# Start phase: the value-weight tile is loaded in the middle of each group of modulation tiles, with row turns, splits and value matmuls reordered on ACT, DVE and PE

A Trainium2 kernel in raw Bass, reviewed for correctness before it was run.

## The reference

~~~python
import math
import jax, jax.numpy as jnp
from jax import lax
import numpy as np
D_MODEL = 2048
BATCH = 1
SEQ = 128
DEPTH = 1
DEC_BATCH = 1
DEC_SEQ = 512
PAST_LEN = 128
GRID_W = 64
D_RNN = 1024
RNN_BLOCKS = 8
RNN_BS = D_RNN // RNN_BLOCKS
CONV_W = 4
CONV_LEFT = 2
LRU_C = 8.0
N_HEADS = 8
HD = 64
VD = 2 * HD
QK_W = N_HEADS * 2 * HD
ATT_W = N_HEADS * VD
Q_BLOCK = 128
ROPE_BASE = 10000.0
ROPE_AXIS_DIM = HD // 2
N_EXPERTS = 16
D_EXPERT = 1024
EC_FACTOR = 2
EPS = 1e-6
IN_COLS = 2 * D_RNN + 2 * QK_W + ATT_W + 2 * D_MODEL
SPLITS = (D_RNN, 2 * D_RNN, 2 * D_RNN + QK_W, 2 * D_RNN + 2 * QK_W, 2 * D_RNN + 2 * QK_W + ATT_W)
kernel_name = 'hybrid_diffusion_rglru_diffattn_ec'
def rmsnorm(x, g):
    xf = x.astype(jnp.float32)
    r = xf * lax.rsqrt(jnp.mean(xf * xf, axis=-1, keepdims=True) + EPS)
    return (r * g.astype(jnp.float32)).astype(x.dtype)
def modulation(cvec, w_mod, b_mod):
    m = jax.nn.silu(cvec) @ w_mod + b_mod
    return m[..., None, :]
def centred_conv(x, w, b):
    n = x.shape[1]
    xp = jnp.pad(x, ((0, 0), (CONV_LEFT, CONV_W - 1 - CONV_LEFT), (0, 0)))
    out = xp[:, 0:n] * w[0]
    for tap in range(1, CONV_W):
        out = out + xp[:, tap:tap + n] * w[tap]
    return out + b
def block_diag(x, w, b):
    B, n, C = x.shape
    xb = x.reshape(B, n, RNN_BLOCKS, RNN_BS)
    y = jnp.einsum('bnki,kij->bnkj', xb, w.astype(x.dtype))
    return y.reshape(B, n, C) + b.astype(x.dtype)
def _lin_comb(left, right):
    a1, b1 = left
    a2, b2 = right
    return a1 * a2, a2 * b1 + b2
def rglru_bidir(xc, wr, br, wi, bi, lam, h0):
    xf = xc.astype(jnp.float32)
    ys = []
    finals = []
    for d, rev in ((0, False), (1, True)):
        r = jax.nn.sigmoid(block_diag(xf, wr[d], br[d]))
        i = jax.nn.sigmoid(block_diag(xf, wi[d], bi[d]))
        log_a = -LRU_C * r * jax.nn.softplus(-lam[d].astype(jnp.float32))
        a = jnp.exp(log_a)
        bterm = jnp.sqrt(-jnp.expm1(2.0 * log_a)) * (i * xf)
        ca, cb = lax.associative_scan(_lin_comb, (a, bterm), reverse=rev, axis=1)
        h = ca * h0[:, d, None, :].astype(jnp.float32) + cb
        ys.append(h)
        finals.append(h[:, 0] if rev else h[:, -1])
    y = ys[0] + ys[1]
    return y.astype(xc.dtype), jnp.stack(finals, axis=1)
def axial_rope(n):
    rows = n // GRID_W
    row = jnp.repeat(jnp.arange(rows), GRID_W).astype(jnp.float32)
    col = jnp.tile(jnp.arange(GRID_W), rows).astype(jnp.float32)
    inv = ROPE_BASE ** (-jnp.arange(0, ROPE_AXIS_DIM, 2, dtype=jnp.float32) / ROPE_AXIS_DIM)
    ang = jnp.concatenate([row[:, None] * inv, col[:, None] * inv], axis=-1)
    return jnp.cos(ang), jnp.sin(ang)
def apply_rope(x, cos, sin):
    cos = cos[None, :, None, None, :].astype(x.dtype)
    sin = sin[None, :, None, None, :].astype(x.dtype)
    x1 = x[..., :HD // 2]
    x2 = x[..., HD // 2:]
    return jnp.concatenate([x1 * cos - x2 * sin, x2 * cos + x1 * sin], axis=-1)
def diff_attn(q, k, v, lam):
    s = jnp.einsum('bqhcd,bkhcd->bhcqk', q, k).astype(jnp.float32) * (HD ** -0.5)
    p = jax.nn.softmax(s, axis=-1)
    pd = p[:, :, 0] - lam * p[:, :, 1]
    return jnp.einsum('bhqk,bkhd->bqhd', pd.astype(v.dtype), v)
def blocked_diff_attn(q, k, v, lam):
    B, n = q.shape[0], q.shape[1]
    nb = n // Q_BLOCK
    qb = q.reshape(B, nb, Q_BLOCK, N_HEADS, 2, HD).swapaxes(0, 1)
    ob = lax.map(lambda qi: diff_attn(qi, k, v, lam), qb)
    return ob.swapaxes(0, 1).reshape(B, n, N_HEADS, VD)
def token_mixer(h, lp, layer_idx, h0, ctx_k, ctx_v, rope):
    B, n, _ = h.shape
    proj = h @ lp['w_in']
    xr, gr, q, k, v, gates = jnp.split(proj, SPLITS, axis=-1)
    xc = centred_conv(xr, lp['conv_w'], lp['conv_b'])
    y, h_fin = rglru_bidir(xc, lp['lru_wr'], lp['lru_br'], lp['lru_wi'], lp['lru_bi'], lp['lru_lam'], h0)
    out_a = (y * jax.nn.gelu(gr)) @ lp['w_a_out']
    q = q.reshape(B, n, N_HEADS, 2, HD)
    k = k.reshape(B, n, N_HEADS, 2, HD)
    v = v.reshape(B, n, N_HEADS, VD)
    lam_init = 0.8 - 0.6 * math.exp(-0.3 * layer_idx)
    lam = (jnp.exp(jnp.sum(lp['lam_q1'].astype(jnp.float32) * lp['lam_k1'].astype(jnp.float32)))
           - jnp.exp(jnp.sum(lp['lam_q2'].astype(jnp.float32) * lp['lam_k2'].astype(jnp.float32)))
           + lam_init)
    if ctx_k is None:
        o = diff_attn(q, k, v, lam)
    else:
        q = apply_rope(q, *rope)
        k = apply_rope(k, *rope)
        k_all = jnp.concatenate([ctx_k.astype(k.dtype), k], axis=1)
        v_all = jnp.concatenate([ctx_v.astype(v.dtype), v], axis=1)
        o = blocked_diff_attn(q, k_all, v_all, lam)
    o = rmsnorm(o, lp['g_sub']) * (1.0 - lam_init)
    out_b = o.reshape(B, n, ATT_W) @ lp['w_b_out']
    ga, gb = jnp.split(jax.nn.sigmoid(gates), 2, axis=-1)
    out = (ga * out_a + gb * out_b) @ lp['w_o']
    return out, k.reshape(B, n, N_HEADS, 2 * HD), v, h_fin
def expert_choice_ffn(h, w_router, w_gate, w_up, w_down):
    B, n, D = h.shape
    cap = EC_FACTOR * n // N_EXPERTS
    aff = jax.nn.softmax((h @ w_router).astype(jnp.float32), axis=-1)
    vals, idx = lax.top_k(aff.swapaxes(1, 2), cap)
    xs = jax.vmap(lambda hb, ib: hb[ib])(h, idx)
    hid = jax.nn.silu(jnp.einsum('becd,edf->becf', xs, w_gate)) * jnp.einsum('becd,edf->becf', xs, w_up)
    ye = jnp.einsum('becf,efd->becd', hid, w_down) * vals[..., None].astype(h.dtype)
    return jax.vmap(lambda ib, yb: jnp.zeros((n, D), yb.dtype).at[ib.reshape(-1)].add(yb.reshape(-1, D)))(idx, ye)
def trunk_layer(x, mod, lp, layer_idx, h0, ctx_k, ctx_v, rope):
    sh1, sc1, g1, sh2, sc2, g2 = jnp.split(mod, 6, axis=-1)
    h = rmsnorm(x, lp['g_pre1']) * (1 + sc1) + sh1
    t, k, v, h_fin = token_mixer(h, lp, layer_idx, h0, ctx_k, ctx_v, rope)
    x = x + g1 * rmsnorm(t, lp['g_post1'])
    h = rmsnorm(x, lp['g_pre2']) * (1 + sc2) + sh2
    f = expert_choice_ffn(h, lp['w_router'], lp['w_e_gate'], lp['w_e_up'], lp['w_e_down'])
    x = x + g2 * rmsnorm(f, lp['g_post2'])
    return x, k, v, h_fin
def setup_inputs(seed: int = 0) -> dict:
    key = jax.random.key(seed)
    ks = jax.random.split(key, 40)
    f32 = jnp.float32
    def nrm(i, shape, scale):
        return jax.random.normal(ks[i], shape, f32) * scale
    u = jax.random.uniform(ks[39], (DEPTH, 2, D_RNN), f32, 0.9, 0.999)
    return {
        'x_prompt': nrm(0, (BATCH, SEQ, D_MODEL), 1.0),
        'x_sample': nrm(1, (DEC_BATCH, DEC_SEQ, D_MODEL), 1.0),
        'cache_k': nrm(2, (DEC_BATCH, DEPTH, PAST_LEN, N_HEADS, 2 * HD), 1.0),
        'cache_v': nrm(3, (DEC_BATCH, DEPTH, PAST_LEN, N_HEADS, VD), 1.0),
        'state_rnn': nrm(4, (DEC_BATCH, DEPTH, 2, D_RNN), 0.5),
        'c': nrm(5, (DEC_BATCH, D_MODEL), 1.0),
        'c_ctx': nrm(6, (D_MODEL,), 1.0),
        'w_mod': nrm(7, (DEPTH, D_MODEL, 6 * D_MODEL), 0.5 * D_MODEL ** -0.5),
        'b_mod': nrm(8, (DEPTH, 6 * D_MODEL), 0.01),
        'g_pre1': 1.0 + nrm(9, (DEPTH, D_MODEL), 0.05),
        'g_post1': 1.0 + nrm(10, (DEPTH, D_MODEL), 0.05),
        'g_pre2': 1.0 + nrm(11, (DEPTH, D_MODEL), 0.05),
        'g_post2': 1.0 + nrm(12, (DEPTH, D_MODEL), 0.05),
        'w_in': nrm(13, (DEPTH, D_MODEL, IN_COLS), D_MODEL ** -0.5),
        'conv_w': nrm(14, (DEPTH, CONV_W, D_RNN), 0.5),
        'conv_b': nrm(15, (DEPTH, D_RNN), 0.01),
        'lru_wr': nrm(16, (DEPTH, 2, RNN_BLOCKS, RNN_BS, RNN_BS), RNN_BS ** -0.5),
        'lru_br': nrm(17, (DEPTH, 2, D_RNN), 0.01),
        'lru_wi': nrm(18, (DEPTH, 2, RNN_BLOCKS, RNN_BS, RNN_BS), RNN_BS ** -0.5),
        'lru_bi': nrm(19, (DEPTH, 2, D_RNN), 0.01),
        'lru_lam': jnp.log(u) - jnp.log1p(-u),
        'lam_q1': nrm(20, (DEPTH, HD), 0.1),
        'lam_k1': nrm(21, (DEPTH, HD), 0.1),
        'lam_q2': nrm(22, (DEPTH, HD), 0.1),
        'lam_k2': nrm(23, (DEPTH, HD), 0.1),
        'g_sub': 1.0 + nrm(24, (DEPTH, VD), 0.05),
        'w_a_out': nrm(25, (DEPTH, D_RNN, D_MODEL), D_RNN ** -0.5),
        'w_b_out': nrm(26, (DEPTH, ATT_W, D_MODEL), ATT_W ** -0.5),
        'w_o': nrm(27, (DEPTH, D_MODEL, D_MODEL), D_MODEL ** -0.5),
        'w_router': nrm(28, (DEPTH, D_MODEL, N_EXPERTS), D_MODEL ** -0.5),
        'w_e_gate': nrm(29, (DEPTH, N_EXPERTS, D_MODEL, D_EXPERT), D_MODEL ** -0.5),
        'w_e_up': nrm(30, (DEPTH, N_EXPERTS, D_MODEL, D_EXPERT), D_MODEL ** -0.5),
        'w_e_down': nrm(31, (DEPTH, N_EXPERTS, D_EXPERT, D_MODEL), D_EXPERT ** -0.5),
    }
def reference(x_prompt, x_sample, cache_k, cache_v, state_rnn, c, c_ctx, w_mod, b_mod,
              g_pre1, g_post1, g_pre2, g_post2, w_in, conv_w, conv_b, lru_wr, lru_br,
              lru_wi, lru_bi, lru_lam, lam_q1, lam_k1, lam_q2, lam_k2, g_sub, w_a_out,
              w_b_out, w_o, w_router, w_e_gate, w_e_up, w_e_down):
    n_lat = x_sample.shape[1]
    rope = axial_rope(n_lat)
    B_ctx = x_prompt.shape[0]
    B_dec = x_sample.shape[0]
    L_past = cache_k.shape[2]
    xp = x_prompt
    xs = x_sample
    ks_out, vs_out, st_out = [], [], []
    for l in range(DEPTH):
        lp = {
            'g_pre1': g_pre1[l], 'g_post1': g_post1[l], 'g_pre2': g_pre2[l], 'g_post2': g_post2[l],
            'w_in': w_in[l], 'conv_w': conv_w[l], 'conv_b': conv_b[l],
            'lru_wr': lru_wr[l], 'lru_br': lru_br[l], 'lru_wi': lru_wi[l], 'lru_bi': lru_bi[l],
            'lru_lam': lru_lam[l], 'lam_q1': lam_q1[l], 'lam_k1': lam_k1[l],
            'lam_q2': lam_q2[l], 'lam_k2': lam_k2[l], 'g_sub': g_sub[l],
            'w_a_out': w_a_out[l], 'w_b_out': w_b_out[l], 'w_o': w_o[l],
            'w_router': w_router[l], 'w_e_gate': w_e_gate[l], 'w_e_up': w_e_up[l], 'w_e_down': w_e_down[l],
        }
        mod_ctx = modulation(c_ctx[None, :], w_mod[l], b_mod[l])
        h0_ctx = jnp.zeros((B_ctx, 2, D_RNN), jnp.float32)
        xp, k_c, v_c, h_c = trunk_layer(xp, mod_ctx, lp, l, h0_ctx, None, None, None)
        ks_out.append(k_c)
        vs_out.append(v_c)
        st_out.append(h_c.astype(state_rnn.dtype))
        mod_lat = modulation(c, w_mod[l], b_mod[l])
        ctx_k = cache_k[:, l].reshape(B_dec, L_past, N_HEADS, 2, HD)
        ctx_v = cache_v[:, l]
        xs, _, _, _ = trunk_layer(xs, mod_lat, lp, l, state_rnn[:, l], ctx_k, ctx_v, rope)
    new_cache_k = jnp.stack(ks_out, axis=1)
    new_cache_v = jnp.stack(vs_out, axis=1)
    new_state_rnn = jnp.stack(st_out, axis=1)
    return (xp, xs, new_cache_k, new_cache_v, new_state_rnn)
_drawn_inputs = setup_inputs
def setup_inputs(seed=0):
    import zlib
    import numpy as np
    out = dict(_drawn_inputs(seed))
    spreads = {}
    factors = {'g_post2': 4.088,
     'lru_br': 27.709,
     'lru_bi': 6.016,
     'lam_q1': 57.784,
     'lam_k1': 25.704,
     'lam_q2': 5.114,
     'lam_k2': 64.0,
     'g_sub': 3.523}
    for name, (base, spread) in spreads.items():
        noise = np.random.default_rng([zlib.crc32(name.encode()), seed]).standard_normal(out[name].shape)
        drawn = base * np.exp(spread * noise) if base else spread * noise
        out[name] = __import__('jax').numpy.asarray(drawn.astype(out[name].dtype))
    for name, factor in factors.items():
        out[name] = (out[name] * factor).astype(out[name].dtype)
    return out
~~~

## The kernel before

This version passed the check below.

Parts that the change does not touch are left out, as marked.

~~~python
from contextlib import ExitStack
import numpy as np
import concourse.bass as bass
from concourse import mybir
F32 = mybir.dt.float32
F32R = mybir.dt.float32r
U32 = mybir.dt.uint32
ALU = mybir.AluOpType
ACT = mybir.ActivationFunctionType
AX = mybir.AxisListType
P = 128
D = 2048
N_LAT, N_CTX = 512, 128
N_TOK = N_LAT + N_CTX
TT = N_TOK // P
HALF = N_TOK // 2
KT = D // P
D_RNN = 1024
NB = D_RNN // P
NH, HD = 8, 64
PAST = 128
NKEY = PAST + N_LAT
NE = 16
D_EXP = 1024
CAP_LAT, CAP_CTX = 2 * N_LAT // NE, 2 * N_CTX // NE
CAP = CAP_LAT + CAP_CTX
EPS = 1e-6
ATT_SCALE = HD ** -0.5
LAM_INIT = 0.2
GRID_W = 64
V_COL, GATE_COL = 4096, 5120
NRAW = 4
NHL = 2
INC = 32
NEH = 3
NSLOT = 8
UNITS = 24
QUADS = [8, 2, 8, 8, 4, 8, NE * 6]
Q_MOD, Q_V, Q_IN, Q_GATE, Q_AB, Q_O, Q_EXP = (sum(QUADS[:i]) for i in range(7))
CW, CB, BR, BI, LAM_, H0, NEG = 0, 4, 5, 7, 9, 11, 13
NPRM = 15
N_PAR = 13
PER_HEAD = 48
NMOD = 3
MOD_TILES = (3, 3, 3, 3, 2, 2, 0, 0)
MOD_FROM = [sum(MOD_TILES[:n]) for n in range(8)]
START = [x for h in range(4) for x in [("mod", m) for m in range(8 * h, 8 * h + 8)] + [("v", h)]]
MOD_AT = {m: i for i, (what, m) in enumerate(START) if what == "mod"}
V_AT = {m: i for i, (what, m) in enumerate(START) if what == "v"}
assert all(i % NRAW == m for m, i in V_AT.items()) and len(START) == (Q_V + 1) * NRAW
ORDER = (4, 2, 3, 0, 1)
XS_GROUPS = (slice(0, 6), slice(6, 12), slice(12, 16))
def rope_tables():
    pos = np.arange(N_LAT)
    row, col = (pos // GRID_W).astype(np.float32), (pos % GRID_W).astype(np.float32)
    axis = HD // 2
    inv = (np.float32(10000.0) ** (-np.arange(0, axis, 2, dtype=np.float32) / np.float32(axis))).astype(np.float32)
    ang = np.concatenate([row[:, None] * inv, col[:, None] * inv], axis=-1).astype(np.float32)
    f = np.arange(P) % (HD // 2)
    sign = np.where(np.arange(P) % HD < HD // 2, -1.0, 1.0).astype(np.float32)
    return np.stack([np.cos(ang).T[f], np.sin(ang).T[f] * sign[:, None]], axis=1).astype(np.float32)
class Own:
    def __init__(self, eng, sem):
        self.eng, self.sem, self.n, self.off = eng, sem, 0, 0
    def done(self, ins):
        ins.then_inc(self.sem, 1)
        self.n += 1
    def settle(self):
        self.eng.wait_ge(self.sem, self.n + self.off)
    def enter(self, it, per):
        self.start, self.per, self.off = self.n, per, it * per
    def leave(self, count):
        assert self.n - self.start == self.per, (self.n - self.start, self.per)
        self.n, self.off = self.start + count * self.per, 0
def trunk(nc, a, out_ctx, out_lat, out_k, out_v, out_state):
    ctx = ExitStack()
    with ctx:
# ... lines 78 to 87 left out
        def sem(name):
            return ctx.enter_context(nc.semaphore(name))
        def dram(name, shape):
            return nc.dram_tensor(name, shape, F32).ap()
        UB = D * 4
# ... lines 93 to 110 left out
        PLACED = {}
# ... lines 112 to 122 left out
        A = place(s0, [("m_rows", [P, 2, 512], F32), ("spare", [P, 3 * 1024], F32), ("junk0", [P, D], F32),
# ... lines 124 to 144 left out
        C = place(s0, [("rope", [P, 2, N_LAT], F32), ("k_turn", [P, N_LAT], F32), ("q_turn", [P, N_LAT], F32),
# ... lines 146 to 176 left out
        L = place(reg1, [(n, [P, N_TOK], F32) for n in
# ... lines 178 to 180 left out
        G = place(s0 + KT * N_TOK * 4, [("gate", [P, 2, 2, N_TOK], F32), ("mix_b", [P, N_TOK], F32)])
# ... lines 182 to 184 left out
        VL = at("vec_rows2", [P, 2, D], F32, late)
        NA, NB_ = 3 * P, 2 * P
# ... lines 187 to 202 left out
        T = place(s0 + TT * D * 4, [("aff", [P, 16], F32), ("affT", [NE, N_TOK], F32), ("vals", [NE, CAP], F32),
# ... lines 204 to 219 left out
        E = place(eb, [("xs", [P, D], F32), ("ye", [P, D], F32), ("hid", [P, D_EXP], F32)])
# ... lines 221 to 229 left out
        Z = place(ra, [("f", [P, TT, D], F32)])
# ... lines 231 to 235 left out
        ps = ctx.enter_context(nc.psum_tensor("ps", [P, 8, 512], F32))
# ... lines 237 to 251 left out
        S = {n: sem(n) for n in (
# ... lines 253 to 276 left out
        LATER = {"state_turned": ("rows_turned", 2), "state_row": ("cols_ready", 1), "state_stored": ("c_loaded", 48),
# ... lines 278 to 284 left out
        CREDIT = {"mod_used": KT, "m_row_ready": 1, "bank_taken": TT, "v_free": 1, "in_taken": 2, "stage_free": 2,
# ... lines 286 to 296 left out
        def gate_slot(j):
            return j % 2
        def split_hi(act, quad, j, fine=False, slot=None):
            quad, j = quad + j // NRAW, j % NRAW
            slot = j if slot is None else slot
            u = quad * NRAW + j
            act.wait_ge(raw_loaded[j], (quad + 1) * INC)
            for p in range(2 if fine else 1):
                act.wait_ge(halves_used, 2 * u + (p + 1 if fine else 2))
                s = half_of(p) if fine else slice(0, D)
                act.activation(w_hi[:, j % NHL, s], raw[:, slot, s], ACT.Copy).then_inc(hi_ready, 1 if fine else 2)
        def split_lo(dve, quad, j, fine=False, slot=None):
            quad, j = quad + j // NRAW, j % NRAW
            slot = j if slot is None else slot
            u = quad * NRAW + j
            for p in range(2 if fine else 1):
                dve.wait_ge(hi_ready, 2 * u + (p + 1 if fine else 2))
                s = half_of(p) if fine else slice(0, D)
                dve.tensor_tensor(w_lo[:, j % NHL, s], raw[:, slot, s], w_hi[:, j % NHL, s].bitcast(F32),
                                  ALU.subtract).then_inc(lo_ready, 1 if fine else 2)
        def f_loaded(t):
            return raw_loaded[t], (Q_EXP * INC if t < NRAW else 0) + (UNITS // NSLOT * NE + 1) * 16
# ... lines 319 to 337 left out
        def start_loaded(eng, i):
            eng.wait_ge(raw_loaded[i % NRAW], (i // NRAW + 1) * INC)
        def v_split_hi(act, kq, fine):
            start_loaded(act, V_AT[kq])
            for p in range(2 if fine else 1):
                act.wait_ge(halves_used, 2 * (Q_V * NRAW + kq) + 2)
                s = half_of(p) if fine else slice(0, D)
                act.activation(w_hi[:, kq % NHL, s], raw[:, kq, s], ACT.Copy).then_inc(hi_ready, 1 if fine else 2)
        def z_tile(k):
            if k < 6:
                return (z_a[:, 0, :], z_a[:, 1, :], z_a[:, 2, :], z_b[:, 0, :], z_b[:, 1, :], C["k"][:])[k]
            return zT[:, k, :] if k < KT - 1 else C["o_n"][:]
        def ab_banks(n, br):
            if n < 2:
                return ((slice(4, 6), slice(0, 2)), (slice(6, 8), slice(2, 4)))[n][br]
            return ((slice(4, 6), slice(6, 8)), (slice(0, 2), slice(2, 4)))[n % 2][br]
        def change(eng, k, drained=True):
            if drained:
                eng.drain().then_inc(phase, 1)
# ... lines 357 to 383 left out
        def _(sp):
# ... lines 385 to 398 left out
            def start_load(i, parts):
                if i >= NRAW:
# ... lines 401 to 403 left out
                    else:
                        sp.wait_ge(lo_ready, 2 * NRAW + 2 * (Q_V * NRAW + n + 1))
                for dst, src in parts:
                    sp.dma_start(dst, src).then_inc(raw_loaded[i % NRAW], INC // 2)
# ... lines 408 to 519 left out
        def _(pool):
# ... lines 521 to 611 left out
            def head(h, last):
# ... lines 613 to 626 left out
                pool.dma_start(d_z[bass.ds(h * P, P), :], L["li0"][:]).then_inc(S["y_stored"], 16)
                if not last:
                    load_head(h + 1)
                else:
# ... lines 631 to 634 left out
                store_gate(2)
                if not last:
                    pool.wait_ge(S["av_done"], h + 1)
                    plain()
                    load_values(h + 1)
                store_gate(3)
                if not last:
                    wait(pool, "o_ready", 2 * h + 2)
                    plain()
# ... lines 644 to 650 left out
            with pool.Fori(0, NH - 1) as h:
                head(h, False)
            head(NH - 1, True)
            pool.wait_ge(S["y_stored"], NH * 16)
            pool.wait_ge(S["pdT_done"], NH * TT)
# ... lines 656 to 713 left out
        def _(act):
# ... lines 715 to 723 left out
            act.activation(A["sc"][:], A["cols1"][:], ACT.Silu).then_inc(S["c_act"], 1)
            act.sem_inc(hi_ready, 2 * Q_V * NRAW)
            def load_x(t):
                src = a["x_sample"][0][t * P:(t + 1) * P, :] if t < TT - 1 else a["x_prompt"][0]
                act.dma_start(x_in[:, t, :], src).then_inc(x_loaded[t % 2], 16)
            def square(t):
# ... lines 730 to 733 left out
                act.activation(stats[:, 8 + t:9 + t], stats[:, t:t + 1], ACT.Sqrt, bias=eps_col, scale=1.0 / D
                               ).then_inc(S["sqrt_x"], 1)
            def take_x(t):
                for kq in (0, 2):
                    act.wait_ge(S["x_turned"], 4 * t + kq + 1)
                    act.activation(xT[:, 4 * kq:4 * kq + 4, t * P:(t + 1) * P],
                                   ps[:, 4 + kq, :].rearrange("p (k n) -> p k n", k=4), ACT.Copy
                                   ).then_inc(S["xt_act"], 1)
            def tokens(k):
                for v, s in ((0, slice(0, N_LAT)), (1, slice(N_LAT, N_TOK))):
                    own.done(act.activation(xT[:, k, s], xT[:, k, s], ACT.Identity, scale=A["A1"][:, v, k:k + 1],
                                            bias=A["cols3"][:, 32 * v + k:32 * v + k + 1]))
                own.settle()
                act.activation(hi[:, k, :], xT[:, k, :], ACT.Copy).then_inc(S["tok_hi"], 1)
            def row_out(s):
                act.wait_ge(S["start_used"], 4 * s + 4)
                if s >= 2:
                    act.wait_ge(S["rows3_turned"], s - 1)
                act.activation(A["m_rows"][:, s % 2, :], ps[:, start_bank(s), :], ACT.Copy).then_inc(S["row_act"], 1)
            load_x(0)
            load_x(1)
            for t in range(TT):
                square(t)
                if t + 2 < TT:
                    load_x(t + 2)
                if t:
                    take_x(t - 1)
            take_x(TT - 1)
            row_out(0)
            row_out(1)
            act.sem_inc(phase, 1)
            for h in range(4):
                if h:
                    row_out(2 * h)
                    row_out(2 * h + 1)
                v_split_hi(act, h, True)
                act.wait_ge(S["a1_ready"], h + 1)
                for k in range(4 * h, 4 * h + 4):
                    tokens(k)
            split_hi(act, Q_V, 4)
            act.wait_ge(S["small_dve"], 1)
            act.activation(A["lams"][0:1, 2:4], A["lams"][0:1, 0:2], ACT.Exp).then_inc(S["small_act"], 1)
            act.wait_ge(S["small_dve"], 2)
            act.activation(A["sp_b"][:], A["sp_a"][:], ACT.Exp, scale=-1.0).then_inc(S["small_act"], 1)
            for kq in range(4):
                split_hi(act, Q_V + 1, kq + 1)
            def gates_hi(n):
                wait(act, "xc_ready", n + 1)
                act.activation(xc_hi[:], C["xc"][:], ACT.Copy).then_inc(S["row_act"], 1)
                act.wait_ge(S["lruw_loaded"], n * 32 + 32)
                act.activation(lw_hi[:], C["lru_w"][:], ACT.Copy).then_inc(S["row_act"], 1)
            for u in range(32):
                split_hi(act, Q_IN + u // 4, u % 4 + 1)
                if u == 31:
                    gates_hi(0)
                act.wait_ge(S["in_a_done"], u + 1)
                wait(act, "stage_free", u - 1)
                act.activation(stage[:, u % 2, 0:HALF], ps[:, 5, 0:HALF], ACT.Copy).then_inc(S["in_taken"], 1)
                act.wait_ge(halves_used, used(u + Q_IN * 4 + 1))
                act.activation(stage[:, u % 2, HALF:N_TOK], ps[:, 6, 0:HALF], ACT.Copy).then_inc(S["in_taken"], 1)
                if u % 8 == 6:
                    wait(act, "mod_used", (u // 8 + 1) * KT)
                    act.activation(acc_hi[:], mod_acc[:], ACT.Copy).then_inc(S["mod_hi"], 1)
# ... lines 797 to 811 left out
            def head(h, final):
# ... lines 813 to 899 left out
                last.then_inc(S["o_sq"], 1)
                if not final:
                    gates_hi(h + 1)
                    take(3, 1)
# ... lines 904 to 910 left out
            with act.Fori(0, NH - 1) as h:
                head(h, False)
            head(NH - 1, True)
            act.sem_inc(phase, 1)
            for k in range(NB, KT - 1):
# ... lines 916 to 931 left out
            def mixed_hi(x, kq, cols):
                for k in range(4 * kq, 4 * kq + 4):
                    if x is hiA and (k == 0 or k >= KT - 2):
                        wait(act, "mix_done", max(k + 1, KT - 2))
                    act.activation(x[:, k, :], mix[:, k, cols], ACT.Copy).then_inc(S["split_in_hi"], 1)
# ... lines 937 to 1031 left out
            def expert(e, par, last):
                a_, b_ = 4 * par, 4 - 4 * par
                for k in range(NEH, UNITS + (0 if last else NEH)):
# ... lines 1035 to 1042 left out
                    if k == 17:
                        for h in range(2):
                            act.wait_ge(S["hidT_done"], 2 * e + h + 1)
                            act.activation(hid_hi[:, 4 * h:4 * h + 4, :].rearrange("p k n -> p (k n)"),
                                           ps[:, (a_, b_)[h], 0:4 * CAP], ACT.Copy).then_inc(S["hidT_hi"], 1)
                    if k == 19 and not last:
                        take_xs(e + 1, 1 - par)
                act.wait_ge(halves_used, used(exp_unit(e, UNITS)))
# ... lines 1051 to 1057 left out
            expert(NE - 2, 0, False)
            expert(NE - 1, 1, True)
            change(act, 5)
            for t in range(TT):
# ... lines 1062 to 1083 left out
        def _(dve):
            give(dve, "m_row_ready", "pdT_taken", "bank_taken", "o_ready", "mix_done", "ye_ready")
            dve.sem_inc(lo_ready, 2 * NRAW + 2 * Q_V * NRAW)
            own = Own(dve, dve_own)
            TS, TTn, STT = dve.tensor_scalar, dve.tensor_tensor, dve.scalar_tensor_tensor
# ... lines 1089 to 1103 left out
            def norm_diagonal(t):
# ... lines 1105 to 1107 left out
                TS(A["diag"][:, t % 2, :], ident[:], stats[:, 16 + t:17 + t], None, ALU.mult).then_inc(S["xn_ready"], 1)
            def take_x(t):
                for kq in (1, 3):
                    dve.wait_ge(S["x_turned"], 4 * t + kq + 1)
                    dve.tensor_copy(xT[:, 4 * kq:4 * kq + 4, t * P:(t + 1) * P],
                                    ps[:, 4 + kq, :].rearrange("p (k n) -> p k n", k=4)).then_inc(S["xt_dve"], 1)
            def mod_columns(s):
                h, g = s // 2, s % 2
                bank, at0 = turn_at(s)
                dve.wait_ge(S["rows3_turned"], s + 1)
                r = ps[:, bank, at0:at0 + 8].rearrange("p (n v) -> p v n", v=2)
                n = 16 * g + 4 * h
                dst = A["cols3"][:].rearrange("p (v n) -> p v n", v=2)[:, :, n:n + 4]
                last = TTn(dst, r, A["cols_b"][:, None, 16 + n:20 + n].to_broadcast([P, 2, 4]), ALU.add)
                if g:
                    own.done(last)
                    own.settle()
                    last = STT(A["A1"][:, :, 4 * h:4 * h + 4], dst, 1.0,
                               A["cols_b"][:, None, 4 * h:4 * h + 4].to_broadcast([P, 2, 4]), ALU.add, ALU.mult)
                last.then_inc(S["a1_ready" if g else "cols_taken"], 1)
            def tokens(k):
                dve.wait_ge(S["tok_hi"], k + 1)
                TTn(lo[:, k, :], xT[:, k, :], hi[:, k, :].bitcast(F32), ALU.subtract).then_inc(S["tok_lo"], 1)
            dve.wait_ge(S["rows_turned"], 2)
            own.done(dve.tensor_copy(A["cols_b"][:], ps[:, 4, 0:48]))
            own.done(dve.tensor_copy(A["cols2"][:], ps[:, 5, 0:105]))
            own.settle()
            for t in range(TT):
                norm_diagonal(t)
                if t:
                    take_x(t - 1)
            take_x(TT - 1)
            mod_columns(0)
            mod_columns(1)
            dve.sem_inc(phase, 1)
            def take_values(c):
                wait(dve, "v_free", c)
                for t in range(TT):
                    if t < TT - 1:
                        dve.wait_ge(S["bank_done"], c * (TT - 1) + t + 1)
                    else:
                        dve.wait_ge(halves_used, used((Q_V + c + 1) * 4))
                    dve.tensor_copy(v_stage[:, t, :], ps[:, t, :]).then_inc(S["bank_taken"], 1)
            for h in range(4):
                if h:
                    mod_columns(2 * h)
                    mod_columns(2 * h + 1)
                if h == 3:
                    dve.sem_inc(S["mod_used"], CREDIT["mod_used"])
                    dve.sem_inc(S["m_row_ready"], 2)
                split_lo(dve, Q_V, h, fine=True)
                for k in range(4 * h, 4 * h + 4):
                    tokens(k)
            split_lo(dve, Q_V, 4)
            dve.wait_ge(par_loaded, N_PAR * 16)
            own.done(TTn(A["lamp"][:], A["lamv"][:, 0:2, :], A["lamv"][:, 2:4, :], ALU.mult))
            own.settle()
            dve.tensor_reduce(A["lams"][0:1, 0:2], A["lamp"][:], AX.X, ALU.add).then_inc(S["small_dve"], 1)
            dve.wait_ge(S["small_act"], 1)
            own.done(TTn(A["lams"][0:1, 4:5], A["lams"][0:1, 2:3], A["lams"][0:1, 3:4], ALU.subtract))
            own.settle()
            TS(A["lams"][0:1, 5:6], A["lams"][0:1, 4:5], LAM_INIT, None, ALU.add).then_inc(S["lam_val"], 1)
            lam16, sa, sb_, sc_, sd = A["cols2"][:, 72:88], A["sp_a"][:], A["sp_b"][:], A["sp_c"][:], A["sp_d"][:]
            own.done(TS(sc_, lam16, -1.0, None, ALU.mult))
            own.settle()
            TTn(sa, lam16, sc_, ALU.max).then_inc(S["small_dve"], 1)
            dve.wait_ge(S["small_act"], 2)
            own.done(TS(sd, sb_, 2.0, None, ALU.add))
            own.settle()
            own.done(dve.reciprocal(sa, sd))
            own.settle()
            own.done(TTn(sb_, sb_, sa, ALU.mult))
            own.settle()
            own.done(TTn(sa, sb_, sb_, ALU.mult))
            own.settle()
            own.done(TS(sd, sa, 1.0 / 15, None, ALU.mult))
            own.settle()
            for n in (13, 11, 9, 7, 5, 3):
# ... lines 1186 to 1199 left out
            for kq in range(4):
                split_lo(dve, Q_V + 1, kq + 1)
            dve.wait_ge(S["lam_spread"], 1)
            own.done(dve.tensor_copy(lam_col, ps[:, 7, 0:1]))
# ... lines 1204 to 1264 left out
            for u in range(32):
                g, n = u // 8, u % 8
                split_lo(dve, Q_IN + u // 4, u % 4 + 1)
                if n == 1 and g:
                    mod_row2(g - 1)
# ... lines 1270 to 1293 left out
            def head(h, final):
                split_lo(dve, Q_GATE + h, 1)
                dve.wait_ge(S["rope_loaded"], 16)
                def rotate(i, x, turned, loaded, dst):
# ... lines 1298 to 1340 left out
                lru_scan(1)
                split_lo(dve, Q_GATE + h, 2, slot=gate_slot(2))
                y = L["li0"][:]
                own.settle()
# ... lines 1345 to 1383 left out
                differ(0)
                if not final:
                    parameters(h + 1)
                for qt in range(1, TT):
                    row_max(qt)
                    if qt == 1:
                        split_lo(dve, Q_GATE + h, 3, slot=gate_slot(3))
                    differ(qt)
                    take_T(qt - 1)
                    if not final and qt in (1, 2):
                        conv(h + 1, qt - 1)
                wait(dve, "v_hi", h + 1)
                TTn(v_lo[:], C["v"][:], v_hi[:].bitcast(F32), ALU.subtract).then_inc(S["v_lo"], 1)
                take_T(4)
                split_lo(dve, Q_GATE + h, 4)
                if not final:
                    conv(h + 1, 2)
# ... lines 1401 to 1587 left out
            for c in range(4):
                for kq in range(4):
                    if c == 0:
                        for k in range(4 * kq + (3 if kq == 0 else 0), 4 * kq + 4):
                            mixed_a(k)
                    split_lo(dve, Q_O + c, kq + 1)
                    if c == 0:
                        for k in range(4 * kq, 4 * kq + 4):
# ... lines 1596 to 1604 left out
            residual(0)
            split_lo(dve, Q_O + 4, 2)
            second_scale(0)
            split_lo(dve, Q_O + 4, 3)
            second_shift(0)
            residual(1)
            split_lo(dve, Q_O + 4, 4)
            evict(1, 0)
            split_lo(dve, Q_O + 5, 1)
            logits(0)
            split_lo(dve, Q_O + 5, 2)
            affinities(0)
            second_scale(1)
            second_shift(1)
            split_lo(dve, Q_O + 5, 3)
            take_affinities(0)
            residual(2)
            logits(1)
            split_lo(dve, Q_O + 5, 4)
            affinities(1)
            evict(1, 1)
            split_lo(dve, Q_O + 6, 1)
            take_affinities(1)
            split_lo(dve, Q_O + 6, 2)
            second_scale(2)
            second_shift(2)
            split_lo(dve, Q_O + 6, 3)
            logits(2)
            split_lo(dve, Q_O + 6, 4)
            affinities(2)
            evict(1, 2)
            for kq in range(4):
                if kq < 3:
                    split_lo(dve, Q_O + 7, kq + 1)
                if kq == 0:
                    take_affinities(2)
# ... lines 1641 to 1665 left out
            def expert(e, par, last):
                a_, b_ = 4 * par, 4 - 4 * par
                for k in range(NEH, UNITS + (0 if last else NEH)):
                    if k == NEH and not last:
                        dve.wait_ge(S["xsT_done"], 3 * e + 3)
                    if k == 12:
# ... lines 1672 to 1688 left out
                    else:
                        exp_split_lo(dve, e + 1, k - UNITS)
                    if k == NEH and not last:
                        dve.tensor_copy(T["idx_e"][0:CAP, :], T["idx_t"][0:CAP, bass.ds(e + 1, 1)]
                                        ).then_inc(S["idx_ready"], 1)
                    if k == 12:
                        dve.tensor_copy(T["sidx"][0:CAP, :], T["idx_t"][0:CAP, bass.ds(e, 1)])
                        dve.tensor_copy(T["val_e"][0:CAP, :], T["val_t"][0:CAP, bass.ds(e, 1)]
                                        ).then_inc(S["val_set"], 1)
                    if k == 19 and not last:
                        take_xs(e + 1, 1 - par)
                dve.wait_ge(S["val_set"], e + 1)
# ... lines 1701 to 1709 left out
            expert(NE - 2, 0, False)
            expert(NE - 1, 1, True)
            change(dve, 5)
            dve.wait_ge(S["g2_loaded"], 32)
# ... lines 1714 to 1734 left out
        def _(pe):
            pe.sem_inc(halves_used, 2 * NHL + 2 * Q_V * NRAW)
            def turn(out, in_, n=P):
                return pe.transpose(out, in_, ident[0:n, 0:n])
            pe.wait_ge(S["c_loaded"], 48)
            turn(ps[:, 7, 0:32], A["rows1"][:], 32).then_inc(S["rows_turned"], 1)
            def turn_x(t):
                pe.wait_ge(S["xn_ready"], t + 1)
                for kq in range(4):
                    if t:
                        pe.wait_ge(S[("xt_act", "xt_dve")[kq % 2]], 2 * (t - 1) + kq // 2 + 1)
                    for k in range(4 * kq, 4 * kq + 4):
                        last = pe.matmul(ps[:, 4 + kq, (k % 4) * P:(k % 4 + 1) * P], x_in[:, t, k * P:(k + 1) * P],
                                         A["diag"][:, t % 2, :], start=True, stop=True)
                    last.then_inc(S["x_turned"], 1)
            def mod_unit(m):
                i, bank, kp = MOD_AT[m], start_bank(m // 4), m % 4
                start_loaded(pe, i)
# ... lines 1753 to 1756 left out
                                     raw[:, i % NRAW, kk * 512:kk * 512 + 512], start=(kp == 0), stop=(kp == 3))
                last.then_inc(S["start_used"], 1)
            def turn_rows(s):
                bank, at0 = turn_at(s)
                pe.wait_ge(S["row_act"], s + 1)
                if s % 2:
                    pe.wait_ge(S["cols_taken"], s // 2 + 1)
                elif s > 2:
                    pe.wait_ge(S["a1_ready"], s // 2)
                for n in range(4):
                    last = pe.matmul(ps[:, bank, at0 + 2 * n:at0 + 2 * n + 2], A["m_rows"][:, s % 2, n * P:(n + 1) * P],
                                     sel2[:], start=True, stop=True)
                last.then_inc(S["rows3_turned"], 1)
            def turn_parameters():
                pe.wait_ge(par_loaded, N_PAR * 16)
                turn(ps[:, 4, 0:48], A["rows3"][:], 48)
                turn(ps[:, 5, 0:105], A["rows2"][:], 105).then_inc(S["rows_turned"], 1)
            def spread_lambda():
                pe.wait_ge(S["lam_val"], 1)
                pe.matmul(ps[:, 7, 0:1], A["ones_row"][:], A["lams"][0:1, 5:6], start=True, stop=True
                          ).then_inc(S["lam_spread"], 1)
            pe.wait_ge(S["c_ready"], 1)
            mod_unit(0)
            mod_unit(1)
            turn_parameters()
            for m in range(2, 8):
                mod_unit(m)
                if m >= 3:
                    turn_x(m - 3)
            turn_rows(0)
            turn_rows(1)
            pe.sem_inc(phase, 1)
            pe.wait_ge(S["xt_act"], 2 * TT)
            pe.wait_ge(S["xt_dve"], 2 * TT)
            def wide(quad, c, first_bank_free, out_sem, tok_wait):
                for kq in range(4):
                    unit_wait(pe, quad, kq)
                    for kk in range(4):
                        k = 4 * kq + kk
                        tok_wait(k)
                        s = slice(kk * 512, (kk + 1) * 512)
                        for t in range(TT):
                            if k == 0:
                                first_bank_free(t)
                            ts = slice(t * P, (t + 1) * P)
                            last = three(pe, ps[:, t, :], hi[:, k, ts], lo[:, k, ts], w_hi[:, kq % 2, s],
                                         w_lo[:, kq % 2, s], k == 0, k == KT - 1)
                            if k == KT - 1 and t < TT - 1:
                                last.then_inc(out_sem, 1)
                    last.then_inc(halves_used, 2)
            def first_values(k, m):
                kq, s = k // 4, slice(k % 4 * 512, k % 4 * 512 + 512)
                if k % 4 == 0:
                    unit_wait(pe, Q_V, kq)
                pe.wait_ge(S["tok_lo"], k + 1)
                for t in range(TT):
                    ts = slice(t * P, (t + 1) * P)
                    last = three(pe, ps[:, t, :], hi[:, k, ts], lo[:, k, ts], w_hi[:, kq % 2, s], w_lo[:, kq % 2, s],
                                 k == 0, k == KT - 1)
                    if k == KT - 1 and t < TT - 1:
                        last.then_inc(S["bank_done"], 1)
                if k % 4 == 3:
                    last.then_inc(halves_used, 2)
                if m is not None:
                    mod_unit(m)
                    mod_unit(m + 1)
            for h in range(1, 4):
                for k in range(4 * h - 4, 4 * h):
                    first_values(k, 8 * h + 2 * (k % 4))
                    if k % 4 == 2:
                        turn_rows(2 * h)
                turn_rows(2 * h + 1)
            for k in range(12, KT):
                first_values(k, None)
            spread_lambda()
            wide(Q_V + 1, 1, lambda t: wait(pe, "bank_taken", t + 1), S["bank_done"], lambda k: None)
            def unit_piece(j, half, ks, bank):
                ms = slice(half * HALF, (half + 1) * HALF)
                for k in ks:
                    s = slice(k * P, (k + 1) * P)
                    wh, wl = w_hi[:, j % 2, s], w_lo[:, j % 2, s]
                    out = ps[:, bank, 0:HALF]
                    pe.matmul(out, wl, hi[:, k, ms], start=(k % 16 == 0), stop=False)
                    pe.matmul(out, wh, lo[:, k, ms], start=False, stop=False)
                    last = pe.matmul(out, wh, hi[:, k, ms], start=False, stop=(k == KT - 1))
                return last
            def sum_mod(g):
                pe.wait_ge(S["mod_lo"], (g + 1) * 2)
                wait(pe, "m_row_ready", g + 2)
                wait(pe, "bank_taken", 2 * TT)
                for b in range(4):
                    s = slice(b * 512, (b + 1) * 512)
                    for v in range(2):
                        pe.matmul(ps[0:2, b, :], sel[:, v, :], acc_hi[:, v, s], start=(v == 0), stop=False)
                        last = pe.matmul(ps[0:2, b, :], sel[:, v, :], acc_lo[v][:, s], start=False, stop=(v == 1))
                last.then_inc(S["mod_summed"], 1)
            pe.wait_ge(S["const_set"], 2)
            with pe.Fori(0, 4) as g:
                for n in range(8):
                    unit_wait(pe, Q_IN + g * 2 + n // 4, n % 4)
                    for half in range(2):
# ... lines 1858 to 1864 left out
            def mean_square(h):
                pe.wait_ge(S["o_sq"], h + 1)
                pe.matmul(ps[:, 2, :], mean_mat[:], o_sq[:, 0:N_LAT], start=True, stop=True)
                pe.matmul(ps[:, 3, 0:P], mean_mat[:], o_sq[:, N_LAT:], start=True, stop=True).then_inc(S["ms_done"], 1)
            def head(h, steps):
                def keys():
# ... lines 1871 to 1875 left out
                def lru(d):
# ... lines 1877 to 1882 left out
                    for i in range(2):
                        for half in range(2):
                            ms = slice(half * HALF, (half + 1) * HALF)
                            last = three(pe, ps[:, 2 * i + half, 0:HALF], lw_hi[:, 2 * d + i, :], lw_lo[:, 2 * d + i, :],
                                         xc_hi[:, ms], xc_lo[:, ms], True, True)
                    last.then_inc(S["lru_mm"], 1)
                def scores(qt):
# ... lines 1890 to 1895 left out
                    for c in range(2):
                        rows = slice(c * HD, (c + 1) * HD)
                        q = C["q"][rows, qt * P:(qt + 1) * P]
                        if qt < TT - 1:
                            for half in range(2):
                                last = pe.matmul(ps[:, 2 * c + half, 0:HALF], q,
                                                 C["k_all"][rows, half * HALF:(half + 1) * HALF], start=True, stop=True)
                        else:
                            last = pe.matmul(ps[:, 2 * c, 0:P], q, C["k_all"][rows, NKEY:], start=True, stop=True)
                    last.then_inc(S["score_done"], 1)
                def turn_probs(qt):
# ... lines 1907 to 1916 left out
                def values():
# ... lines 1918 to 1923 left out
                    wait(pe, "pdT_taken", h * TT + TT)
                    three(pe, ps[:, 1, 0:P], v_hi[:, TT, :], v_lo[:, TT, :], pc_hi[:], pc_lo[:], True, True
                          ).then_inc(S["av_done"], 1)
                work = {"keys": keys, "values": values, "mean": lambda: mean_square(h)}
# ... lines 1928 to 1965 left out
            unit_wait(pe, Q_AB, 0)
            ab_part(0, 0, ab_banks(0, 0), True)
            mean_square(NH - 1)
            pe.sem_inc(phase, 1)
# ... lines 1970 to 1972 left out
            wait(pe, "o_ready", 2 * NH)
            ab_part(0, 1, ab_banks(0, 1), True)
            unit_wait(pe, Q_AB, 1)
            ab_part(1, 1, ab_banks(1, 1))
# ... lines 1977 to 1989 left out
            leave(pe)
            def o_unit(ps_, c, kq, amid=None):
                b, n = o_banks(ps_, c)
                x_hi, x_lo = ((hiA, loA), (hiB, loB))[ps_]
                unit_wait(pe, Q_O + 4 * ps_ + c, kq)
                for kk in range(4):
# ... lines 1996 to 2012 left out
                    if kk == 3:
                        last.then_inc(halves_used, 2)
                    if amid is not None:
                        amid(kk)
            def turn_x2_group(q, g, bank):
                if g == 0:
# ... lines 2019 to 2065 left out
            for c in range(4):
                for kq in range(4):
# ... lines 2068 to 2072 left out
                    if c == 2 and kq == 1:
                        wait(pe, "bias_in", 1)
                        pe.matmul(ps[:, 0, 64:64 + 2 * NE], mean_mat[:], bias_sum[:].rearrange("p v e -> p (v e)"),
                                  start=True, stop=True).then_inc(S["bias_out"], 1)
            def amid_second(c, kq):
                turns_at, routes_at = (2, 3) if c == 0 else (1, 2)
                def amid(kk):
                    if kk == 0 and (c, kq) in ((1, 2), (2, 0), (3, 0)):
                        turn_affinities(c - 1)
# ... lines 2082 to 2152 left out
_INS = ["x_prompt", "x_sample", "cache_k", "cache_v", "state_rnn", "c", "c_ctx", "w_mod", "b_mod", "g_pre1", "g_post1",
# ... lines 2154 to 2156 left out
_OUTS = [(1, N_CTX, D), (1, N_LAT, D), (1, 1, N_CTX, NH, 2 * HD), (1, 1, N_CTX, NH, 2 * HD), (1, 1, 2, D_RNN)]
def kernel(**inputs):
# ... lines 2159 to 2165 left out
    for n, x in given.items():
        arrays[f"in_{n}"] = x
        aps[n] = nc.dram_tensor(f"in_{n}", x.shape, mybir.dt.from_np(x.dtype), kind="ExternalInput").ap()
    outs = [nc.dram_tensor(f"out_{i}", s, F32, kind="ExternalOutput").ap() for i, s in enumerate(_OUTS)]
# ... lines 2170 to 2173 left out
~~~

## The change

The change brings each value-weight tile in earlier, after four modulation tiles instead of eight, so that its hi/lo split overlaps the remaining modulation work. In groups 1 to 3, ACT and DVE now split the tile before the second modulation row of the group is finished, and in the first group they take the first modulation row before the last token tile. PE redistributes the `mod_unit` calls between `first_values` steps. PE also turns the odd modulation row of groups 1 to 3 inside a value step, so that the row copy can overlap the first value matmuls of that step.

~~~diff
--- before.py
+++ after.py
@@ -43,9 +43,10 @@
 PER_HEAD = 48
 NMOD = 3
 MOD_TILES = (3, 3, 3, 3, 2, 2, 0, 0)
 MOD_FROM = [sum(MOD_TILES[:n]) for n in range(8)]
-START = [x for h in range(4) for x in [("mod", m) for m in range(8 * h, 8 * h + 8)] + [("v", h)]]
+START = [x for h in range(4) for x in [("mod", 8 * h + m) for m in range(4)] + [("v", h)]
+         + [("mod", 8 * h + m) for m in range(4, 8)]]
 MOD_AT = {m: i for i, (what, m) in enumerate(START) if what == "mod"}
 V_AT = {m: i for i, (what, m) in enumerate(START) if what == "v"}
 assert all(i % NRAW == m for m, i in V_AT.items()) and len(START) == (Q_V + 1) * NRAW
 ORDER = (4, 2, 3, 0, 1)
@@ -757,17 +758,18 @@
                 if t + 2 < TT:
                     load_x(t + 2)
                 if t:
                     take_x(t - 1)
-            take_x(TT - 1)
             row_out(0)
             row_out(1)
+            take_x(TT - 1)
             act.sem_inc(phase, 1)
             for h in range(4):
                 if h:
                     row_out(2 * h)
+                v_split_hi(act, h, True)
+                if h:
                     row_out(2 * h + 1)
-                v_split_hi(act, h, True)
                 act.wait_ge(S["a1_ready"], h + 1)
                 for k in range(4 * h, 4 * h + 4):
                     tokens(k)
             split_hi(act, Q_V, 4)
@@ -1135,10 +1137,10 @@
             for t in range(TT):
                 norm_diagonal(t)
                 if t:
                     take_x(t - 1)
+            mod_columns(0)
             take_x(TT - 1)
-            mod_columns(0)
             mod_columns(1)
             dve.sem_inc(phase, 1)
             def take_values(c):
                 wait(dve, "v_free", c)
@@ -1148,15 +1150,15 @@
                     else:
                         dve.wait_ge(halves_used, used((Q_V + c + 1) * 4))
                     dve.tensor_copy(v_stage[:, t, :], ps[:, t, :]).then_inc(S["bank_taken"], 1)
             for h in range(4):
+                split_lo(dve, Q_V, h, fine=True)
                 if h:
                     mod_columns(2 * h)
                     mod_columns(2 * h + 1)
                 if h == 3:
                     dve.sem_inc(S["mod_used"], CREDIT["mod_used"])
                     dve.sem_inc(S["m_row_ready"], 2)
-                split_lo(dve, Q_V, h, fine=True)
                 for k in range(4 * h, 4 * h + 4):
                     tokens(k)
             split_lo(dve, Q_V, 4)
             dve.wait_ge(par_loaded, N_PAR * 16)
@@ -1780,11 +1782,12 @@
             mod_unit(1)
             turn_parameters()
             for m in range(2, 8):
                 mod_unit(m)
+                if m == 7:
+                    turn_rows(0)
                 if m >= 3:
                     turn_x(m - 3)
-            turn_rows(0)
             turn_rows(1)
             pe.sem_inc(phase, 1)
             pe.wait_ge(S["xt_act"], 2 * TT)
             pe.wait_ge(S["xt_dve"], 2 * TT)
@@ -1803,9 +1806,9 @@
                                          w_lo[:, kq % 2, s], k == 0, k == KT - 1)
                             if k == KT - 1 and t < TT - 1:
                                 last.then_inc(out_sem, 1)
                     last.then_inc(halves_used, 2)
-            def first_values(k, m):
+            def first_values(k, amid=None):
                 kq, s = k // 4, slice(k % 4 * 512, k % 4 * 512 + 512)
                 if k % 4 == 0:
                     unit_wait(pe, Q_V, kq)
                 pe.wait_ge(S["tok_lo"], k + 1)
@@ -1814,21 +1817,44 @@
                     last = three(pe, ps[:, t, :], hi[:, k, ts], lo[:, k, ts], w_hi[:, kq % 2, s], w_lo[:, kq % 2, s],
                                  k == 0, k == KT - 1)
                     if k == KT - 1 and t < TT - 1:
                         last.then_inc(S["bank_done"], 1)
+                    if amid is not None and t == 1:
+                        turn_rows(amid)
                 if k % 4 == 3:
                     last.then_inc(halves_used, 2)
-                if m is not None:
+            def mod_units(a, b):
+                for m in range(a, b):
                     mod_unit(m)
-                    mod_unit(m + 1)
-            for h in range(1, 4):
-                for k in range(4 * h - 4, 4 * h):
-                    first_values(k, 8 * h + 2 * (k % 4))
-                    if k % 4 == 2:
-                        turn_rows(2 * h)
-                turn_rows(2 * h + 1)
+            mod_units(8, 9)
+            first_values(0)
+            mod_units(9, 11)
+            first_values(1)
+            mod_units(11, 13)
+            first_values(2)
+            turn_rows(2)
+            mod_units(13, 16)
+            first_values(3, amid=3)
+            mod_units(16, 18)
+            first_values(4)
+            mod_units(18, 20)
+            first_values(5)
+            mod_units(20, 21)
+            first_values(6)
+            turn_rows(4)
+            mod_units(21, 24)
+            first_values(7, amid=5)
+            mod_units(24, 26)
+            first_values(8)
+            mod_units(26, 28)
+            first_values(9)
+            mod_units(28, 30)
+            first_values(10)
+            turn_rows(6)
+            mod_units(30, 32)
+            first_values(11, amid=7)
             for k in range(12, KT):
-                first_values(k, None)
+                first_values(k)
             spread_lambda()
             wide(Q_V + 1, 1, lambda t: wait(pe, "bank_taken", t + 1), S["bank_done"], lambda k: None)
             def unit_piece(j, half, ks, bank):
                 ms = slice(half * HALF, (half + 1) * HALF)
~~~

## The check

The check is the build for the chip, then a run in the instruction-level simulator with its race detector on. The run must end, and the outputs must be finite and agree with the reference within bounds. The ways it can end:

A. it passes
B. a data race: two accesses to the same memory (SBUF, PSUM or DRAM) that nothing orders, a PSUM bank conflict among them
C. a semaphore race: a wait that different increments can meet, or an increment or clear that is not ordered with a wait and can change what the wait sees
D. deadlock or hang: instructions wait on each other for ever, whether the build finds the cycle, the simulator stops, or the run times out
E. NaN or inf turns up in an output or on the way
F. wrong values: finite, but they differ from the reference by more than the check allows
G. a read of memory that was never written or still holds another tile's data, or an access out of bounds
H. the build refuses the kernel: no space, an operand or instruction that the hardware rules do not allow, or a check of the builder such as low-precision accumulation
I. the chip stops the program with an error

## The review, before the run

**Ring of raw slots, the riskiest part.** `START` item i lands in `raw[:, i % NRAW]` with NRAW = 4. `start_load(i)` first waits for item i-4 to be consumed. For a value tile that wait is `sp.wait_ge(lo_ready, 2 * NRAW + 2 * (Q_V * NRAW + n + 1))`. The lines for the mod case are not shown; the natural form is a wait on `start_used`.

The new order for h = 0 is:
- m0 to m3 at items 0 to 3
- v0 at item 4
- m4 to m7 at items 5 to 8

The other value tiles sit at 13, 22 and 31. The assert on slots and length holds (4, 13, 22, 31 mod 4 = 0, 1, 2, 3; length 36).

The new fact is that m7, item 8, reuses slot 0 straight after v0. Its load needs `lo_ready` >= 8 + 2*33 = 74. DVE starts that semaphore at `2 * NRAW + 2 * Q_V * NRAW` = 72. The missing 2 can come only from the two fine halves of `split_lo(dve, Q_V, 0, fine=True)`. In the old order v0 was item 8, and the load waiting on it was m11, well after the first phase.

**Each engine in the first phase.**
- PE: `mod_unit(7)` calls `start_loaded(pe, 8)`, which wants `raw_loaded[0]` >= 96, so item 8 must have landed. `turn_rows(0)` stands after it, under `if m == 7`, and `turn_rows(1)` comes later still.
- ACT: `row_out(1)` waits for `start_used` >= 8, which is `mod_unit(7)`. `v_split_hi(act, 0, True)` comes only after it, in the h loop.
- DVE: `mod_columns(0)` waits for `rows3_turned` >= 1, which PE gives after `mod_unit(7)`. `mod_columns(1)` waits for 2. `split_lo` for v0 is behind both, and it also needs `hi_ready` from ACT.
- SP: blocked in `start_load(8)` until that `split_lo` is done.

The cycle is: load of m7, v0 split, `row_out(1)` and `mod_columns(0)`, `mod_unit(7)`, load of m7. No credit breaks it. If the load did not wait, it would overwrite v0 before the split, but the visible `else` branch does wait.

**Later groups.** The reorder of ACT and DVE handles these.
- m15 (item 17) needs v1 split. ACT splits v1 after `row_out(2)`, DVE before `mod_columns(2)`, and the `halves_used` wait of 68 is met by the initial 4 + 64.
- m23 needs v2 split, which needs `halves_used` 70 from `first_values(3)`. PE issues that before `mod_units(16, 18)`.
- m31 needs v3 split, which needs 72 from `first_values(7)`, also earlier.

So only h = 0 was left with both rows ahead of the split.

**PSUM.** `first_values` uses banks 0 to 4. `turn_rows(amid)` at t == 1 must use another bank, and the old interleaving already required that. `turn_at` is not shown. `turn_rows(0)` now precedes `turn_x(4)`, so its bank must lie outside 4 to 7. That deserves a look, but PE does not get that far.

**Counts.** `mod_units` covers 8 to 31 once each and in order. `turn_rows` runs once for each of 0 to 7. `halves_used` still rises by 2 at k % 4 == 3, from the last `three`, because `turn_rows` keeps its own `last`. Every `turn_rows(s)` is emitted after the mod units of row s.

**Loads after START.** The last four items are now m28 to m31 instead of m29 to m31 and v3. The waits of the next quad are not shown. They are safe if they follow `START[i - NRAW]` or `start_used`.

**Numerics and shapes.** Operands and accumulation order of every product are unchanged.

**Least trusted place.** The load of m7 into slot 0 behind v0.

Chances: A 2, B 2, C 1, D 93, E 0, F 1, G 0, H 1, I 0.

Forecast: D

## The result

The version deadlocked.

~~~text
DeadlockException: Deadlock detected!
simulate(): machine quiescent with 45 timeline(s) still parked — deadlock:
  core 0 I-1239: parked on SemWait { wait: SyncWait { sync_type: semaphore, id: 152, ant_name: Some("bank_taken"), wait_mode: sem_ge_imm, wait_value: Some(10), wait_reg: None }, receive_overhead_ns: 8 }
  core 0 I-1911: parked on SemWait { wait: SyncWait { sync_type: semaphore, id: 141, ant_name: Some("start_used"), wait_mode: sem_ge_imm, wait_value: Some(8), wait_reg: None }, receive_overhead_ns: 8 }
  core 0 I-1913: parked on DeviceAcquire { device: Engine { engine: Activation, component: WAIT_STAGE }, role: OTHER, parts: DeviceParts { mask: 65535, mode: 0 } }
  core 0 I-1915: parked on DeviceAcquire { device: Engine { engine: Activation, component: WAIT_STAGE }, role: OTHER, parts: DeviceParts { mask: 65535, mode: 0 } }
  core 0 I-1916: parked on DeviceAcquire { device: Engine { engine: Activation, component: WAIT_STAGE }, role: OTHER, parts: DeviceParts { mask: 65535, mode: 0 } }
  core 0 I-225: parked on SemWait { wait: SyncWait { sync_type: semaphore, id: 112, ant_name: Some("lo_ready"), wait_mode: sem_ge_imm, wait_value: Some(74), wait_reg: None }, receive_overhead_ns: 0 }
  core 0 I-3767: parked on SemWait { wait: SyncWait { sync_type: semaphore, id: 147, ant_name: Some("rows3_turned"), wait_mode: sem_ge_imm, wait_value: Some(1), wait_reg: None }, receive_overhead_ns: 7 }
  core 0 I-3769: parked on DeviceAcquire { device: Engine { engine: DVE, component: WAIT_STAGE }, role: OTHER, parts: DeviceParts { mask: 65535, mode: 0 } }
  core 0 I-3771: parked on DeviceAcquire { device: Engine { engine: DVE, component: WAIT_STAGE }, role: OTHER, parts: DeviceParts { mask: 65535, mode: 0 } }
  core 0 I-3773: parked on DeviceAcquire { device: Engine { engine: DVE, component: WAIT_STAGE }, role: OTHER, parts: DeviceParts { mask: 65535, mode: 0 } }
  core 0 I-3775: parked on DeviceAcquire { device: Engine { engine: DVE, component: WAIT_STAGE }, role: OTHER, parts: DeviceParts { mask: 65535, mode: 0 } }
  core 0 I-3776: parked on DeviceAcquire { device: Engine { engine: DVE, component: WAIT_STAGE }, role: OTHER, parts: DeviceParts { mask: 65535, mode: 0 } }
  core 0 I-6438: parked on DeviceAcquire { device: Engine { engine: PE, component: WAIT_STAGE }, role: OTHER, parts: DeviceParts { mask: 65535, mode: 0 } }
  core 0 I-6438: parked on SemWait { wait: SyncWait { sync_type: semaphore, id: 100, ant_name: Some("raw_loaded0"), wait_mode: sem_ge_imm, wait_value: Some(96), wait_reg: None }, receive_overhead_ns: 29 }
[cut]
~~~

## The repair

A later version passed the same check. Against the failing version:

~~~diff
--- before.py
+++ after.py
@@ -38,20 +38,20 @@
 QUADS = [8, 2, 8, 8, 4, 8, NE * 6]
 Q_MOD, Q_V, Q_IN, Q_GATE, Q_AB, Q_O, Q_EXP = (sum(QUADS[:i]) for i in range(7))
 CW, CB, BR, BI, LAM_, H0, NEG = 0, 4, 5, 7, 9, 11, 13
 NPRM = 15
 N_PAR = 13
 PER_HEAD = 48
 NMOD = 3
 MOD_TILES = (3, 3, 3, 3, 2, 2, 0, 0)
 MOD_FROM = [sum(MOD_TILES[:n]) for n in range(8)]
-START = [x for h in range(4) for x in [("mod", 8 * h + m) for m in range(4)] + [("v", h)]
-         + [("mod", 8 * h + m) for m in range(4, 8)]]
+START = [("mod", m) for m in range(8)] + [("v", 0)] + [x for h in range(1, 4) for x in [
+    ("mod", 8 * h + m) for m in range(4)] + [("v", h)] + [("mod", 8 * h + m) for m in range(4, 8)]]
 MOD_AT = {m: i for i, (what, m) in enumerate(START) if what == "mod"}
 V_AT = {m: i for i, (what, m) in enumerate(START) if what == "v"}
 assert all(i % NRAW == m for m, i in V_AT.items()) and len(START) == (Q_V + 1) * NRAW
 ORDER = (4, 2, 3, 0, 1)
 XS_GROUPS = (slice(0, 6), slice(6, 12), slice(12, 16))
 def rope_tables():
     pos = np.arange(N_LAT)
     row, col = (pos // GRID_W).astype(np.float32), (pos % GRID_W).astype(np.float32)
     axis = HD // 2
@@ -756,18 +756,19 @@
             for t in range(TT):
                 square(t)
                 if t + 2 < TT:
                     load_x(t + 2)
                 if t:
                     take_x(t - 1)
             row_out(0)
             row_out(1)
             take_x(TT - 1)
+            act.wait_ge(S["xt_act"], 2 * TT)
             act.sem_inc(phase, 1)
             for h in range(4):
                 if h:
                     row_out(2 * h)
                 v_split_hi(act, h, True)
                 if h:
                     row_out(2 * h + 1)
                 act.wait_ge(S["a1_ready"], h + 1)
                 for k in range(4 * h, 4 * h + 4):
~~~

## Which parts matter

Each of these was run through the same check:

- only the part of the repair at lines 47 to 48 (from `START = [x for h in range(4) for x in [("mod", 8 * h + m) for m in ran`) of the failing version: failed with a data race ("RaceCondition: Single-core race (core 0) / READ(xT_62) without proper synchronization with prior op WRITE(xT_62) which is Activation instruction #31, but this READ is only synchronized with Activation instructions through #30. / Prior Instruction I-1913 : ACT Activation wait:S[x_turned]>=17 out=[dt.float32@xT_62_set+512:[[10240, 128], [640, 4], [1, 128]]] in=[dt.float32@ps_set+2048:[[4096, 128], [1, 512]], 0, 1, 0] func=ActivationFunctionType.Copy  update:S[xt_act]++1")
- only the part of the repair at lines 765 to 765 (from `act.sem_inc(phase, 1)`) of the failing version: deadlocked, as before

## Why

**The fault.** `START` places v0 between m3 and m4. Its items 4 to 8 are then v0, m4, m5, m6, m7. With NRAW = 4, v0 (item 4) and m7 (item 8) share `raw` slot 0, so m7 can be loaded only after v0 has been split.

The waiters and holders, in code order on each engine:

- The load side reaches `start_load(8)`. The item before it in slot 0 is v0, so it waits for `lo_ready` >= `2 * NRAW + 2 * (Q_V * NRAW + n + 1)` = 8 + 2 * 33 = 74. DVE seeds `lo_ready` with 8 + 64 = 72. The missing 2 come from `split_lo(dve, Q_V, 0, fine=True)`. This is I-225.
- DVE has that split in its `h` loop, after `mod_columns(0)` and `mod_columns(1)`. `mod_columns(0)` waits for `rows3_turned` >= 1. This is I-3767.
- PE gives the first `rows3_turned` in `turn_rows(0)`, after `mod_unit(7)`. `mod_unit(7)` waits for `raw_loaded[0]` >= (8 // 4 + 1) * 32 = 96, which only the load of item 8 can give. This is I-6438, and the cycle closes.

A second cycle runs through ACT. `row_out(1)` waits for `start_used` >= 8 (I-1911), and the eighth increment is `mod_unit(7)`. `v_split_hi(act, 0, True)` stands after `row_out(1)`, and DVE's split needs its `hi_ready`. Moving `turn_rows(0)` ahead of m7 would therefore not have been enough (not run). The entries on `WAIT_STAGE` queue behind these waits.

**The repair of the deadlock.** The new `START` puts m0 to m7 at items 0 to 7 and v0 at item 8, for the first group only. Both modulation rows of that group can then finish before v0 is split. The next item in slot 0 is m11, which PE takes after `first_values(1)`, well after v0's split. This is a cure, because the circular need is gone. The run with this part alone gets past this point and ends in a data race instead. The run with only the second part deadlocks as before.

**A second fault underneath.** With only the `START` part, the race detector reports a read of `xT` that is not ordered after an ACT write. That write waits for `x_turned` >= 17 = 4 * 4 + 0 + 1, so it is `take_x(TT - 1)` with kq = 0. The reader that fits is `tokens(k)` on ACT, over columns 512 to 639.

Before the change, `row_out(1)` came after `take_x(TT-1)`. The chain `row_act`, `turn_rows(1)`, `mod_columns(1)`, `a1_ready` therefore also covered the write. The change put `take_x(TT-1)` after `row_out(1)`, so `a1_ready` now vouches for ACT only through `row_out(1)`. That fits "only synchronized with Activation instructions through #30".

The added line `act.wait_ge(S["xt_act"], 2 * TT)` restores the order: two increments for each of five tiles make 10. It supplies a real order and does not merely quiet the detector. On DVE, `mod_columns(1)` still follows `take_x(TT-1)`, so its own tiles stay covered.

**Not involved.** The redistributed `mod_units` calls, `amid`, the split placed between the rows of groups 1 to 3 and the later mid-group v tiles all stay in the version that passed.

**Not settled.** The shown messages do not name the reader of `xT`. The mod branch of `start_load` is left out. The log does not place the waiter on `bank_taken` >= 10, but in the shown code `bank_taken` is given, beyond its starting credit, by `take_values`, which depends on `first_values`, so the waiter is most likely downstream of the cycle.

## On a chip

The deadlock would hang a chip too, because the waits and increments form a closed circle in the code, and the Trainium skill's page "Debugging Trainium Hangs" lists unsatisfiable semaphore waits among the causes of kernel hangs. Whether the hidden `xT` race would give stale values on a chip is not shown: the skill's VectorE page measured stale same-engine reads for consecutive DVE ops and for one ScalarE accumulator case, not for this ACT pattern.

## The review in hindsight

The review was right. It turned the item order into slots, found that "m7, item 8, reuses slot 0 straight after v0", computed 74 against a seed of 72, and then placed the v0 split behind both rows on ACT and DVE. The wait values it named (74, 96, 8 and 1) are the waits in the log. Its check of the later groups is borne out too, since their mid-group tiles stay in the version that passed.

It has one real gap. The diff moves `take_x(TT - 1)` after `row_out(1)` on ACT, and the review never asks what had ordered that write before the reads in `tokens`. Its list speaks of PSUM banks and counts but not of `xT`, and it gives B a chance of 2.

Following `a1_ready` back through `mod_columns(1)`, `turn_rows(1)` and `row_act` would have shown that the chain ends at `row_out(1)`, which the move put ahead of the write. The deadlock hid this, so the forecast of the first failure was not affected.

## What to carry to other kernels

When a load order over a ring of slots changes, list each item with its slot and ask what must finish before that slot is free again. If that work stands, on any engine, behind something that needs the later item, and the later item's load waits for that work, the kernel deadlocks. When an instruction is moved past another one that signals, trace which later reads were ordered by that signal, because the moved write may have lost its only cover. A deadlock can hide such a race, so check every moved line even after one fault has been found.
